# A change to a kernel

A Trainium2 kernel in raw Bass. Each change is traced through the code before it is run; then its result is given, and at the end why.

## The inputs

From the reference program:

~~~python
D_MODEL = 1024
BATCH = 1
SEQ = 2048
DEPTH = 1
CHUNK = 64
Q_BLOCK = 128
MLA_HEADS = 8
MLA_NOPE = 64
MLA_ROPE = 32
MLA_V = 64
MLA_Q_RANK = 256
MLA_KV_RANK = 128
ROPE_THETA = 10000.0
D_MLA = MLA_HEADS * MLA_V
HG_HEADS = 4
HG_DK = 128
HG_DV = 128
D_HG = HG_HEADS * HG_DV
D_MIX = D_MLA + D_HG
IN_SIZES = (MLA_Q_RANK, MLA_KV_RANK, MLA_ROPE, HG_HEADS * HG_DK, HG_HEADS * HG_DV, HG_HEADS * HG_DK, HG_HEADS * HG_DV)
IN_COLS = sum(IN_SIZES)
N_GROUPS = 4
EXPERTS_PER_GROUP = 8
N_EXPERTS = N_GROUPS * EXPERTS_PER_GROUP
TOP_K = 2
D_EXPERT = 512
MOE_BLOCK = 128
RMS_EPS = 1e-6
LN_EPS = 1e-5
ALPHA = (2.0 * DEPTH) ** 0.25
BETA = (8.0 * DEPTH) ** -0.25
kernel_name = "hybrid_mla_hgrn2_hiermoe_deepnorm"
~~~

The reference program's inputs, by name, type and shape:

~~~text
x: float32 [1, 2048, 1024]
positions: int32 [1, 2048]
w_in: float32 [1, 1024, 2464]
q_norm_g: float32 [1, 256]
w_uq: float32 [1, 256, 768]
kv_norm_g: float32 [1, 128]
w_ukv: float32 [1, 128, 1024]
mla_out_g: float32 [1, 512]
hg_lb_logits: float32 [2, 512]
hg_norm_g: float32 [1, 128]
w_out: float32 [1, 1024, 1024]
ln1_g: float32 [1, 1024]
ln1_b: float32 [1, 1024]
w_router_group: float32 [1, 1024, 4]
b_router_group: float32 [1, 4]
w_router_expert: float32 [1, 1024, 32]
b_router_expert: float32 [1, 32]
w1: float32 [1, 32, 1024, 512]
w3: float32 [1, 32, 1024, 512]
w2: float32 [1, 32, 512, 1024]
ln2_g: float32 [1, 1024]
ln2_b: float32 [1, 1024]
~~~

## The kernel

This version passes the check below. Parts that the changes do not touch are left out, as marked.

~~~python
from contextlib import ExitStack
import numpy as np
import concourse.bass as bass
from concourse import mybir
F32 = mybir.dt.float32
I32 = mybir.dt.int32
U32 = mybir.dt.uint32
F32R = mybir.dt.float32r
ALU = mybir.AluOpType
ACT = mybir.ActivationFunctionType
AX = mybir.AxisListType.X
P = 128
SEQ, DM = 2048, 1024
KT = DM // P
# ... lines 15 to 21 left out
NT = SEQ // P
# ... lines 23 to 25 left out
NB = (SEQ * 2 + NE * (P - 1)) // P
FIELD = 64
LEAST = SEQ * 2 // P
NBP = NB + 3
SPAN = 256
NS = SEQ // SPAN
C = 32
NC = SPAN // C
TAIL_AT = SEQ - SPAN
# ... lines 35 to 53 left out
        self.op, self.cell, self.sem = op, cell, sem
# ... lines 55 to 64 left out
def shape_constants():
# ... lines 66 to 79 left out
    col[:, C_PAD] = SEQ + 1 + s
# ... lines 81 to 113 left out
def phase_a(nc, t, d):
    with ExitStack() as ctx:
        sb = lambda name, shape, dt=F32: ctx.enter_context(nc.sbuf_tensor(name, shape, dt))
        sems = []
        def sem(name):
            sems.append(nc.alloc_semaphore(name))
            return sems[-1]
        psum = lambda name: ctx.enter_context(nc.psum_tensor(name, [P, 512], F32))
# ... lines 122 to 163 left out
        r_ready = sem("r_ready"); r_turned = sem("r_turned"); r_out = sem("r_out"); c_steps = sem("c_steps"); stored = sem("r_stored")
# ... lines 165 to 180 left out
        with nc.Block() as block:
            @block.sync
            def _(sp):
                def store(m):
                    sp.wait_ge(r_out, m * 2 + 2)
                    sp.dma_start(rT[:, :, bass.ds(m * SPAN, SPAN)], ot[:]).then_inc(stored, 16)
# ... lines 187 to 215 left out
                sp.dma_start(pos_i, d["positions"].broadcast_to([P, SEQ])).then_inc(pos_loaded, 16)
# ... lines 217 to 227 left out
                sp.wait_ge(stored, 16 * NS)
# ... lines 229 to 385 left out
            def _(act):
# ... lines 387 to 417 left out
                def span(m, last):
# ... lines 419 to 462 left out
                    since(act, stored, m * 16)
# ... lines 464 to 700 left out
def phase_b(nc, t, d):
    with ExitStack() as ctx:
        sb = lambda name, shape, dt=F32: ctx.enter_context(nc.sbuf_tensor(name, shape, dt))
        sem = lambda name: ctx.enter_context(nc.semaphore(name))
        psum = lambda name, n=512: ctx.enter_context(nc.psum_tensor(name, [P, n], F32))
# ... lines 706 to 708 left out
        qT = sb("qT", [P, 2, SEQ])
        kT = sb("kT", [P, 4, SEQ])
        vs = sb("v_split", [P, 3, NT, 2 * VD], F32R)
        pr = [t["krp"]] + [sb(f"pr{i}", [P, SEQ]) for i in range(3)]
# ... lines 713 to 738 left out
        with nc.Block() as block:
# ... lines 740 to 930 left out
            def _(v):
                at = slice(TAIL_AT, SEQ)
# ... lines 933 to 1053 left out
        self.eng, self.sem, self.base, self.n = eng, sem, base, 0
# ... lines 1055 to 1058 left out
def phase_c(nc, t, d):
    with ExitStack() as ctx:
        sb = lambda name, shape, dt=F32: ctx.enter_context(nc.sbuf_tensor(name, shape, dt))
        sem = lambda name: ctx.enter_context(nc.semaphore(name))
        psum = lambda name, n=512: ctx.enter_context(nc.psum_tensor(name, [P, n], F32))
        wr, rb, ga = (t[n] for n in ("wr", "rb", "ga"))
        g1 = sb("g1", [P, DM]); b1 = sb("b1", [P, DM])
        c_loaded = sem("c_loaded")
        wh = sb("wo_hi", [P, KT, DM], F32R); wl = sb("wo_lo", [P, KT, DM], F32R)
        rts = sb("rts", [P, 4, 2 * P])
        rh = sb("rts_hi", [P, 2, 4, P], F32R); rl = sb("rts_lo", [P, 2, 4, P], F32R)
        xs = sb("xs", [P, 2, DM])
# ... lines 1071 to 1075 left out
        hp = sb("hp", [P, 2, DM])
# ... lines 1077 to 1088 left out
        normed = sem("normed"); h_steps = sem("h_steps"); h_ready = sem("h_ready"); stored = [sem("h_stored0"), sem("h_stored1")]
# ... lines 1090 to 1100 left out
        zd = d["z"][0:SEQ].rearrange("(s i p) n -> s i p n", p=P, i=2)
# ... lines 1102 to 1111 left out
        with nc.Block() as block:
            @block.sync
            def _(sp):
# ... lines 1115 to 1126 left out
                sp.dma_start(g1[:], d["ln1_g"].broadcast_to([P, DM])).then_inc(g_loaded, 16)
                sp.dma_start(b1[:], d["ln1_b"].broadcast_to([P, DM])).then_inc(g_loaded, 16)
                for name in ("rows", "before", "token"):
                    sp.dma_start(t[name][:], d[name]).then_inc(r_consts, 16)
                def step(m, last):
# ... lines 1132 to 1134 left out
                    for i in range(2):
# ... lines 1136 to 1141 left out
                        sp.dma_start(hd[m, i], hp[:, i]).then_inc(stored[i], 16)
                        sp.dma_start(zd[m, i], hp[:, i]).then_inc(stored[i], 16)
# ... lines 1144 to 1146 left out
                for i in range(2):
                    sp.wait_ge(stored[i], 32 * STEPS)
# ... lines 1149 to 1284 left out
            def _(v):
# ... lines 1286 to 1303 left out
                def step(m, first, last):
# ... lines 1305 to 1312 left out
                    for i in range(2):
                        v.wait_ge(mixed, m * 2 + 1 + i)
                        v.wait_ge(x_loaded, m * 16 + 16)
                        if not first:
                            v.wait_ge(stored[i], m * 32)
# ... lines 1318 to 1369 left out
def phase_d(nc, t, d):
    with ExitStack() as ctx:
        sb = lambda name, shape, dt=F32: ctx.enter_context(nc.sbuf_tensor(name, shape, dt))
        sem = lambda name: ctx.enter_context(nc.semaphore(name))
# ... lines 1374 to 1384 left out
        rk = ctx.enter_context(nc.psum_tensor("dW", [P, 2, LATE, NE], F32))
        tk = ctx.enter_context(nc.psum_tensor("dT", [P, 512], F32))
        sh = ctx.enter_context(nc.psum_tensor("dS", [P, 512], F32))
        xr = ctx.enter_context(nc.psum_tensor("dX", [P, 512], F32))
# ... lines 1389 to 1393 left out
        with nc.Block() as block:
# ... lines 1395 to 1440 left out
                step(v.tensor_scalar(t["last"][:], bend[:, NE - 1:NE], -1.0, None, ALU.add))
# ... lines 1442 to 1490 left out
            def _(sp):
# ... lines 1492 to 1495 left out
                sp.dma_start(d["z"][SEQ:SEQ + P], d["h"][0:P]).then_inc(copied, 16)
                sp.wait_ge(copied, 16)
def phase_e(nc, t, d):
    with ExitStack() as ctx:
        sb = lambda name, shape, dt=F32: ctx.enter_context(nc.sbuf_tensor(name, shape, dt))
        sem = lambda name: ctx.enter_context(nc.semaphore(name))
        psum = lambda name, n=512: ctx.enter_context(nc.psum_tensor(name, [P, n], F32))
        class Weights:
            def __init__(self, name, k, n):
                self.src = d[name][0].rearrange("e (k p) n -> e p k n", p=P)
                self.raw = t[name + "_raw"]
                self.hi = sb(name + "_hi", [P, k, n], F32R) if name != "w2" else t["at_row"][:].rearrange("p a (k b) r -> p (a k) (b r)", k=k // 2)
                self.k = k
                self.loaded = t[name + "_loaded"]
                self.hi_ready, self.lo_ready = sem(name + "_hi_ready"), sem(name + "_lo_ready")
                self.used = sem(name + "_used")
            def words(self, o):
                return self.raw[:, bass.ds((o & 1) * self.k, self.k)]
        w1, w3, w2 = Weights("w1", KT, DE), Weights("w3", KT, DE), Weights("w2", DE // P, DM)
        idx, xg, idx_ready, gathered = t["idx"], t["xg"], t["idx_ready"], t["gathered"]
        sidx = sb("sidx", [P, 1], U32); gcol = sb("gcol", [P, 1])
        spare = t["at_tok"][:].rearrange("p k n r -> p (k n r)")
        xh, xl = (spare[:, i * DM:(i + 1) * DM].rearrange("p (k n) -> p k n", k=KT) for i in range(2))
        uh, ul = (spare[:, 2 * DM + i * DE:2 * DM + (i + 1) * DE].rearrange("p (k n) -> p k n", k=DE // P) for i in range(2))
        up = sb("up", [P, DE])
        y = sb("y", [P, DM])
        X = [psum("eX0"), psum("eX1")]; U = psum("eU"); H1 = psum("eH1"); H3 = psum("eH3"); Y = [psum("eY0"), psum("eY1")]
        x_turned = sem("xg_turned"); xh_ready = sem("xh_ready"); xl_ready = sem("xl_ready")
        silu = sem("silu_done"); gated = sem("gated"); up_turned = sem("up_turned"); uh_ready = sem("uh_ready"); ul_ready = sem("ul_ready")
        y_dve = sem("y_dve"); y_act = sem("y_act"); stored = sem("y_added"); held = t["hold_e"]; gate_ready = sem("gate_ready"); home_ready = sem("home_ready")
        def by_side(eng, b, act):
            if isinstance(b, int):
                act(b & 1)
            else:
                for side in range(2):
                    with eng.If((b & 1) == side):
                        act(side)
        four = lambda a: a.rearrange("p (k n) -> p k n", k=4)
        def cell(eng, name, b):
            low, top = {"ords": (0, NE * (FIELD ** 3 + FIELD ** 2 + FIELD + 1)), "bexp": (0, NE - 1), "last": (LEAST - 1, NB - 1)}[name]
            col = t[name][0:1, b:b + 1] if isinstance(b, int) else t[name][0:1, bass.ds(b, 1)]
            return eng.value_load(col, min_val=low, max_val=top)
        class Order:
            def __init__(self, eng, b):
                word = cell(eng, "ords", b)
                field = lambda n: (word >> (6 * n)) & (FIELD - 1)
                self.after, self.here, self.before, self.before2 = (field(n) for n in (3, 2, 1, 0))
        def blocks(eng, stage):
            last = cell(eng, "last", 0)
            stage(0)
            stage(1)
            with eng.Fori(2, NB) as b:
                with eng.If(b <= last):
                    stage(b)
            return last
        def where_new(eng, o, before, act):
            with eng.If(o > before):
                act(o, before)
        with nc.Block() as block:
            @block.sync
            def _(sp):
                def load(w, b, o, before):
                    e = cell(sp, "bexp", b)
                    def fetch(side):
                        if before is not None:
                            sp.wait_ge(w.hi_ready, before)
                        sp.dma_start(w.raw[:, side * w.k:(side + 1) * w.k].bitcast(F32),
                                     w.src[bass.ds(e, 1)].rearrange("o p k n -> p (o k) n")).then_inc(w.loaded, 16)
                    by_side(sp, o, fetch)
                def other(b, o, before, *ws):
                    where_new(sp, o, before, lambda o, before: [load(w, b, o, before) for w in ws])
                def stage(b):
                    if isinstance(b, int) and b == 0:
                        return
                    order = Order(sp, b)
                    other(b, order.here, order.before, w1, w3)
                    if not isinstance(b, int):
                        other(b - 1, order.before, order.before2, w2)
                for name, src in (("g2", "ln2_g"), ("b2", "ln2_b")):
                    sp.dma_start(t[name][:], d[src].broadcast_to([P, DM])).then_inc(t["ln2_loaded"], 16)
# ... lines 1576 to 1581 stand in the diff
                def gather(b, before):
                    if not isinstance(b, int) or b > 0:
                        pool.wait_ge(gathered, b * 16)
                    if not isinstance(b, int) or b > 1:
                        pool.wait_ge(x_turned, b * 2 - 2)
                    pool.wait_ge(idx_ready, b + 1)
                    hold(nc.gpsimd, before)
                    def fetch(side):
                        nc.gpsimd.indirect_dma_start(out=xg[:, side], out_offset=None, in_=d["h"],
                                                     in_offset=bass.IndirectOffsetOnAxis(ap=idx[:, side:side + 1], axis=0)).then_inc(gathered, 16)
                    by_side(pool, b, fetch)
                def scatter(b, before):
                    pool.wait_ge(home_ready, b + 1)
                    pool.wait_ge(y_dve, b + 1)
                    pool.wait_ge(y_act, b + 1)
                    hold(nc.gpsimd, before)
                    nc.gpsimd.indirect_dma_start(out=d["z"], out_offset=bass.IndirectOffsetOnAxis(ap=sidx[:, 0:1], axis=0),
                                                 in_=y[:], in_offset=None, compute_op=ALU.add).then_inc(stored, 16)
                def stage(b):
                    if not isinstance(b, int) or b > 1:
                        gather(b + 1, b * 2 - 1)
                        scatter(b - 2, b * 2)
                    else:
                        gather(b + 1, b + 1)
                last = blocks(pool, stage)
                scatter(last - 1, last * 2 + 1)
                scatter(last, last * 2 + 2)
                pool.wait_ge(gathered, last * 16 + 32)
                pool.wait_ge(stored, last * 16 + 16)
                hold(nc.gpsimd, last * 2 + 3)
            @block.tensor
            def _(pe):
                def turn_x(b):
                    pe.wait_ge(gathered, b * 16 + 16)
                    if not isinstance(b, int) or b > 0:
                        pe.wait_ge(xh_ready, b * 2)
                        pe.wait_ge(xl_ready, b * 2)
                    def turn(side):
                        for k in range(KT):
                            ins = pe.transpose(X[k // 4][:, (k % 4) * P:(k % 4 + 1) * P], xg[:, side, k * P:(k + 1) * P], t["ident"][:])
                            if k % 4 == 3:
                                ins.then_inc(x_turned, 1)
                    by_side(pe, b, turn)
                def first(b, o):
                    for w, H, free in ((w1, H1, silu), (w3, H3, gated)):
                        if not isinstance(b, int) or b > 0:
                            pe.wait_ge(free, b)
                        pe.wait_ge(w.hi_ready, o)
                        if w is w1:
                            pe.wait_ge(xh_ready, b * 2 + 2)
                            pe.wait_ge(xl_ready, b * 2 + 2)
                        for k in range(KT):
                            pe.matmul(H[:], xh[:, k, :], w.hi[:, k, :], start=(k == 0), stop=False)
                            pe.matmul(H[:], xl[:, k, :], w.hi[:, k, :], start=False, stop=False)
                        pe.wait_ge(w.lo_ready, o)
                        lo = w.words(o)
                        for k in range(KT):
                            ins = pe.matmul(H[:], xh[:, k, :], lo[:, k, :], start=False, stop=(k == KT - 1))
                        ins.then_inc(w.used, 1)
                def second(b, o):
                    if not isinstance(b, int) or b > 0:
                        pe.wait_ge(y_dve, b)
                        pe.wait_ge(y_act, b)
                    pe.wait_ge(uh_ready, b + 1)
                    pe.wait_ge(ul_ready, b + 1)
                    pe.wait_ge(w2.hi_ready, o)
                    K2 = DE // P
                    for half in range(2):
                        at = slice(half * 512, (half + 1) * 512)
                        for k in range(K2):
                            pe.matmul(Y[half][:], uh[:, k, :], w2.hi[:, k, at], start=(k == 0), stop=False)
                            pe.matmul(Y[half][:], ul[:, k, :], w2.hi[:, k, at], start=False, stop=False)
                    pe.wait_ge(w2.lo_ready, o)
                    lo = w2.words(o)
                    for half in range(2):
                        at = slice(half * 512, (half + 1) * 512)
                        for k in range(K2):
                            ins = pe.matmul(Y[half][:], uh[:, k, :], lo[:, k, at], start=False, stop=(k == K2 - 1))
                    ins.then_inc(w2.used, 1)
                def turn_up(b):
# ... lines 1662 to 1694 left out
            def _(act):
# ... lines 1696 to 1701 left out
                def y_part(b):
                    act.wait_ge(w2.used, b + 1)
                    act.wait_ge(gate_ready, b + 1)
                    if not isinstance(b, int) or b > 0:
                        act.wait_ge(stored, b * 16)
                    nc.scalar.activation(y[:, 512:], Y[1][:], ACT.Copy, scale=gcol[:, 0:1]).then_inc(y_act, 1)
                def stage(b):
                    later = not isinstance(b, int) or b > 0
                    order = Order(act, b)
                    act.wait_ge(w1.used, b + 1)
                    if later:
                        act.wait_ge(up_turned, b)
                    nc.scalar.activation(up[:], H1[:], ACT.Silu).then_inc(silu, 1)
                    if later:
                        split_hi(act, w2, b - 1, order.before, order.before2)
                    split_hi(act, w1, b + 1, order.after, order.here)
                    x_part(b + 1)
                    split_hi(act, w3, b + 1, order.after, order.here)
                    if later:
                        y_part(b - 1)
                    act.wait_ge(up_turned, b + 1)
                    if later:
                        act.wait_ge(w2.used, b)
                    nc.scalar.copy(uh, four(U[:])).then_inc(uh_ready, 1)
                split_hi(act, w1, 0)
                x_part(0)
                split_hi(act, w3, 0)
                last = blocks(act, stage)
                order = Order(act, last)
                split_hi(act, w2, last, order.here, order.before)
                y_part(last)
            @block.vector
            def _(v):
                def index(b):
                    if not isinstance(b, int) or b > 1:
                        v.wait_ge(gathered, b * 16 - 16)
                    v.tensor_scalar(idx[:, bass.ds(b & 1, 1)], t["tok"][:, bass.ds(b, 1)], 0.0, None, ALU.add).then_inc(idx_ready, 1)
                def x_part(b):
                    for n in range(2):
                        v.wait_ge(xh_ready, b * 2 + 1 + n)
                        v.tensor_tensor(xl[:, 4 * n:4 * n + 4, :], four(X[n][:]), xh[:, 4 * n:4 * n + 4, :].bitcast(F32),
                                        ALU.subtract).then_inc(xl_ready, 1)
                def y_part(b):
                    v.wait_ge(w2.used, b + 1)
                    if not isinstance(b, int) or b > 0:
                        v.wait_ge(stored, b * 16)
                    v.tensor_scalar(sidx[:], t["home"][:, bass.ds(b, 1)], 0.0, None, ALU.add).then_inc(home_ready, 1)
                    v.wait_ge(gate_ready, b + 1)
                    v.tensor_scalar(y[:, 0:512], Y[0][:], gcol[:, 0:1], None, ALU.mult).then_inc(y_dve, 1)
                def gate(b):
                    if not isinstance(b, int) or b > 0:
                        v.wait_ge(y_act, b)
                        v.wait_ge(y_dve, b)
                    v.tensor_scalar(gcol[:], t["share"][:, bass.ds(b, 1)], 1.0, None, ALU.mult).then_inc(gate_ready, 1)
                def stage(b):
                    later = not isinstance(b, int) or b > 0
                    order = Order(v, b)
                    index(b + 2)
                    if later:
                        gate(b - 1)
                        split_lo(v, w2, b - 1, order.before, order.before2)
                    v.wait_ge(silu, b + 1)
                    v.wait_ge(w3.used, b + 1)
                    v.tensor_tensor(up[:], up[:], H3[:], ALU.mult).then_inc(gated, 1)
                    x_part(b + 1)
                    split_lo(v, w1, b + 1, order.after, order.here)
                    if later:
                        y_part(b - 1)
                    v.wait_ge(uh_ready, b + 1)
                    v.tensor_tensor(ul, four(U[:]), uh.bitcast(F32), ALU.subtract).then_inc(ul_ready, 1)
                    split_lo(v, w3, b + 1, order.after, order.here)
                index(1)
                x_part(0)
                split_lo(v, w1, 0)
                split_lo(v, w3, 0)
                last = blocks(v, stage)
                order = Order(v, last)
                gate(last)
                split_lo(v, w2, last, order.here, order.before)
                y_part(last)
def phase_f(nc, t, d):
    with ExitStack() as ctx:
# ... lines 1784 to 1804 stand in the diff
                sp.wait_ge(stored, 16 * NT)
            @block.gpsimd
            def _(pool):
                pool.wait_ge(loaded, 32)
                for i in range(0, NT, 2):
                    pool.wait_ge(scaled, i + 1)
                    nc.gpsimd.tensor_tensor(z[:, i], z[:, i], b2[:], ALU.add).then_inc(done, 1)
            @block.scalar
            def _(act):
                def take_root(i):
                    act.wait_ge(aggr, i + 1)
                    nc.scalar.activation(sd[:, i:i + 1], mv[:, i, 1:2], ACT.Sqrt, bias=t["cols"][:, C_ZEPS:C_ZEPS + 1]).then_inc(root, 1)
                def norm(i):
                    act.wait_ge(factored, i * 2 + 2)
                    nc.scalar.activation(z[:, i], z[:, i], ACT.Identity, scale=rstd[:, i:i + 1], bias=nmr[:, i:i + 1]).then_inc(normed, 1)
                def add_up(i):
                    act.wait_ge(z_loaded[i], 16)
                    if i > 1:
                        act.wait_ge(sums, i - 1)
                    nc.scalar.activation(junk[:], z[:, i], ACT.Copy, accum_out=s1[:, i:i + 1]).then_inc(sums, 1)
                    act.wait_ge(sums, i)
                    nc.scalar.activation(junk[:], z[:, i], ACT.Square, accum_out=s2[:, i:i + 1]).then_inc(sums, 1)
                add_up(1)
                take_root(0)
                take_root(1)
                for i in range(0, NT, 2):
                    norm(i)
                    if i + 2 < NT:
                        add_up(i + 3)
                        take_root(i + 2)
                    norm(i + 1)
                    if i + 2 < NT:
                        take_root(i + 3)
            @block.vector
            def _(v):
                hold = Hold("memset", t["cell"], held_v)
                def moment(i):
                    mean, var = mv[:, i, 0:1], mv[:, i, 1:2]
                    v.wait_ge(sums, i + 1)
                    v.tensor_scalar(mean, s1[:, i:i + 1], 1.0 / DM, None, ALU.mult).then_inc(moments, 1)
                    v.wait_ge(moments, i)
                    v.tensor_scalar(s1[:, i:i + 1], mean, mean, None, ALU.mult).then_inc(moments, 1)
                    v.wait_ge(moments, i + 1)
                    v.tensor_scalar(var, s2[:, i:i + 1], 1.0 / DM, s1[:, i:i + 1], ALU.mult, ALU.subtract).then_inc(aggr, 1)
                def measure(i):
                    if odd(i):
                        return moment(i)
                    v.wait_ge(z_loaded[i], 16)
                    for half in range(2):
                        v.bn_stats(st[:, i, half], z[:, i, half * 512:(half + 1) * 512]).then_inc(stats, 1)
                    v.wait_ge(stats, i + 2)
                    hold(v, i // 2)
                    v.bn_aggr(mv[:, i], st[:, i]).then_inc(aggr, 1)
                def factors(i):
                    v.wait_ge(root, i + 1)
                    v.reciprocal(rstd[:, i:i + 1], sd[:, i:i + 1]).then_inc(factored, 1)
                    v.wait_ge(factored, i * 2 + 1)
                    v.tensor_scalar(nmr[:, i:i + 1], mv[:, i, 0:1], rstd[:, i:i + 1], -1.0, ALU.mult, ALU.mult).then_inc(factored, 1)
                def gain(i):
                    v.wait_ge(normed, i + 1)
                    v.tensor_tensor(z[:, i], z[:, i], g2[:], ALU.mult).then_inc(scaled, 1)
                    if odd(i):
                        v.wait_ge(scaled, i + 1)
                        v.tensor_tensor(z[:, i], z[:, i], b2[:], ALU.add).then_inc(done_dve, 1)
                v.wait_ge(loaded, 32)
                measure(0)
                moment(1)
                factors(0)
                factors(1)
                for i in range(0, NT, 2):
                    gain(i)
                    if i + 2 < NT:
                        measure(i + 2)
                        moment(i + 3)
                        factors(i + 2)
                    gain(i + 1)
                    if i + 2 < NT:
                        factors(i + 3)
def build(nc, d):
    with ExitStack() as ctx:
        t = {}
        def keep(ctx, name, shape, dt=F32):
            t[name] = ctx.enter_context(nc.sbuf_tensor(name, shape, dt))
        for name in ("ident", "fold", "causal", "ones"):
            keep(ctx, name, [P, P])
        keep(ctx, "stack", [P, VD])
        keep(ctx, "cols", [P, 8])
        keep(ctx, "cell", [P, 8])
        keep(ctx, "lg", [P, NT, NG + NE])
        t["w_in_loaded"] = [ctx.enter_context(nc.semaphore(f"w_in_loaded{i}")) for i in range(len(W_PARTS) + 2)]
        t["x_loaded"] = ctx.enter_context(nc.semaphore("x_loaded"))
        with ExitStack() as attn:
            part = [P, KT, D_HG]
            with ExitStack() as early:
                for name in ("wi_lo", "wi_hi", "wq_lo"):
                    keep(early, name, part, F32R)
            keep(attn, "cqn", [P, 2, SEQ])
            for name in ("ckvn", "krp", "trig", "turns"):
                keep(attn, name, [P, SEQ])
            t["late_raw"] = t["turns"][:, 0:3 * SPAN].rearrange("p (n s) -> p n s", n=3)
            t["late_root"] = t["turns"][:, 3 * SPAN:5 * SPAN].rearrange("p (n s) -> p n s", n=2)
            for name, n in (("gq", 2), ("gkv", 1)):
                keep(attn, name, [P, n])
            with ExitStack() as proj:
                with ExitStack() as early:
                    for name in ("wq_hi", "wg_lo", "wg_hi"):
                        keep(early, name, part, F32R)
                keep(proj, "pos_i", [P, 2, SEQ], I32)
                keep(proj, "xT1_hi", [P, KT, SPAN], F32R)
                keep(proj, "xT1_lo", [P, KT, SPAN], F32R)
                for name, n in (("cqr", 3), ("csq", 3), ("crs", 2)):
                    keep(proj, name, [P, 2, n, SPAN])
                for name in ("wf_lo", "wf_hi"):
                    keep(proj, name, part, F32R)
                t["w_lo"] = {w: t[f"w{w}_lo"] for w in "fiqg"}
                t["w_hi"] = {w: t[f"w{w}_hi"] for w in "fiqg"}
                t["restart"] = t["lg"][:].rearrange("p a b -> p (a b)")[:, SPAN:2 * SPAN]
                keep(proj, "xt", [P, 2, DM])
                for name, n in (("ghg", 1), ("lb", HG), ("oml", HG), ("noml", HG)):
                    keep(proj, name, [P, n])
                phase_a(nc, t, d)
            phase_b(nc, t, d)
        route_and_experts(nc, t, d)
def route_and_experts(nc, t, d):
    with ExitStack() as ctx:
        def keep(ctx, name, shape, dt=F32):
            t[name] = ctx.enter_context(nc.sbuf_tensor(name, shape, dt))
        for name, dt in (("share", F32), ("home", I32), ("tok", I32), ("bexp", I32), ("ords", I32)):
            keep(ctx, name, [P, NBP], dt)
        keep(ctx, "last", [P, 1], I32)
        keep(ctx, "idx", [P, 2], U32)
        for name in ("ln2_loaded", "idx_ready", "gathered", "hold_e", "w1_loaded", "w3_loaded", "w2_loaded"):
            t[name] = ctx.enter_context(nc.semaphore(name))
        for name, shape in (("rows", [3 * NE + P]), ("before", [P]), ("token", [NT]), ("carry", [NE]), ("gexp", [NT, NG]), ("de", [NT]),
                            ("oh", [2, NT, NE]), ("q", [2, NT]), ("wr", [KT, NG + NE]), ("rb", [NG + NE]), ("ga", [4])):
            keep(ctx, name, [P] + shape)
        for name in ("at_row", "at_tok"):
            keep(ctx, name, [P, 2, NT, P], F32R)
# ... lines 1943 to 1948 stand in the diff
            keep(experts, "xg", [P, 2, DM])
            phase_d(nc, t, d)
            phase_e(nc, t, d)
        phase_f(nc, t, d)
INPUTS = ("x", "positions", "w_in", "q_norm_g", "w_uq", "kv_norm_g", "w_ukv", "mla_out_g", "hg_lb_logits", "hg_norm_g",
          "w_out", "ln1_g", "ln1_b", "w_router", "b_router", "w1", "w3", "w2", "ln2_g", "ln2_b")
SCRATCH = (("xT", (NS, 2, P, KT, SPAN), F32), ("rT", (D_HG, SEQ), F32), ("a", (SEQ, HEADS * VD), F32), ("h", (SEQ, DM), F32), ("z", (SEQ + P, DM), F32))
def kernel(**inputs):
    import concourse.bacc as bacc
    from concourse.bass_utils import run_bass_kernel_spmd as run
    laid = lay_out(inputs)
    arrays = {n: laid[n] for n in INPUTS}
    arrays.update(shape_constants())
    arrays = {"in_" + n: np.ascontiguousarray(a) for n, a in arrays.items()}
    nc = bacc.Bacc("TRN2", target_bir_lowering=False, num_devices=1)
    d = {n[3:]: nc.dram_tensor(n, a.shape, mybir.dt.from_np(a.dtype), kind="ExternalInput").ap() for n, a in arrays.items()}
    for name, shape, dt in SCRATCH:
        d[name] = nc.dram_tensor("scratch_" + name, shape, dt, kind="Internal").ap()
    d["out"] = nc.dram_tensor("out", (1, SEQ, DM), F32, kind="ExternalOutput").ap()
    build(nc, d)
    r = run(nc, [arrays], core_ids=[0])
    return r.results[0]["out"]
~~~

## The check

Each version is built for the chip and then run in the instruction-level simulator with its race detector on. The run must end, and the outputs must be finite and agree with the reference within bounds. A version can fail by a data race, a semaphore race, a deadlock, NaN or inf, wrong values, a read of memory that it has not written, or a refusal by the build. The simulator fills memory that was never written with NaN and refuses most reads of bytes that still belong to an earlier tile.

## Change 1, to the kernel above

~~~diff
--- before.py
+++ after.py
@@ -1576,6 +1576,9 @@
                 last = blocks(sp, stage)
                 order = Order(sp, last)
                 other(last, order.here, order.before, w2)
+                sp.wait_ge(stored, last * 16 + 16)
+                for i in range(NT):
+                    sp.dma_start(t["fz"][:, i], d["z"][i * P:(i + 1) * P]).then_inc(t["z_loaded"][i], 16)
             @block.gpsimd
             def _(pool):
                 hold = Hold("add", t["cell"], held)
@@ -1784,21 +1787,18 @@
         sb = lambda name, shape, dt=F32: ctx.enter_context(nc.sbuf_tensor(name, shape, dt))
         sem = lambda name: ctx.enter_context(nc.semaphore(name))
         g2, b2, loaded = t["g2"], t["b2"], t["ln2_loaded"]
-        z = sb("fz", [P, NT, DM])
+        z = sb("fz_kept", [P, NT, DM])
         st = sb("fst", [P, NT, 2, 6]); mv = sb("fmv", [P, NT, 2]); sd = sb("fsd", [P, NT]); rstd = sb("frstd", [P, NT]); nmr = sb("fnmr", [P, NT])
         junk = sb("fjunk", [P, DM]); s1 = sb("fs1", [P, NT]); s2 = sb("fs2", [P, NT])
         odd = lambda i: i % 2 == 1
         sums = sem("f_sums"); moments = sem("f_moments"); done_dve = sem("f_done_dve")
-        z_loaded = [sem(f"f_z{i}") for i in range(NT)]
+        z_loaded = t["z_loaded"]
         stats = sem("f_stats"); aggr = sem("f_aggr"); root = sem("f_root"); factored = sem("f_factored")
         normed = sem("f_normed"); scaled = sem("f_scaled"); done = sem("f_done"); stored = sem("f_stored"); held_v = sem("hold_fv")
-        zd = d["z"][0:SEQ].rearrange("(i p) n -> i p n", p=P)
         od = d["out"][0].rearrange("(i p) n -> i p n", p=P)
         with nc.Block() as block:
             @block.sync
             def _(sp):
-                for i in range(NT):
-                    sp.dma_start(z[:, i], zd[i]).then_inc(z_loaded[i], 16)
                 for i in range(NT):
                     sp.wait_ge(done_dve if odd(i) else done, i // 2 + 1)
                     sp.dma_start(od[i], z[:, i]).then_inc(stored, 16)
@@ -1943,6 +1943,9 @@
         phase_c(nc, t, d)
         for name in ("g2", "b2"):
             keep(ctx, name, [P, DM])
+        t["z_loaded"] = [ctx.enter_context(nc.semaphore(f"f_z{i}")) for i in range(NT)]
+        with ExitStack() as norm:
+            keep(norm, "fz", [P, NT, DM])
         with ExitStack() as experts:
             for name, k, n in (("w1", KT, DE), ("w3", KT, DE), ("w2", DE // P, DM)):
                 keep(experts, name + "_raw", [P, 2 * k, n], F32R)
~~~

### Trace

1. The hunks, in order.
   - Hunk 1: SP in `phase_e` gains `wait_ge(stored, last * 16 + 16)` and 16 DMAs from `d["z"]` to `t["fz"][:, i]`, each adding 16 to `t["z_loaded"][i]`.
   - Hunk 2: `phase_f` renames its z tensor `fz_kept`, takes `z_loaded` from `t`, and drops `zd` and its 16 loads.
   - Hunk 3: after `phase_c`, 16 semaphores `f_z{i}` are kept on `ctx`. `fz` `[P, NT, DM]` is allocated on stack `norm`, which closes at once, before the `experts` allocations.

2. Which bytes does `fz` cover? It takes 16 * 1024 * 4 = 65,536 bytes per partition. After it is freed, `w1_raw` `[P, 16, 512]` takes 32,768, `w3_raw` another 32,768, and `w2_raw` `[P, 8, 1024]` 32,768; `xg` follows. With stack placement `fz` covers exactly `w1_raw` and `w3_raw`, and neither `w2_raw` nor `xg`. The new DMAs therefore overwrite live names, so ordering decides.

3. Has every scatter ended at the new wait? `blocks` runs stages 0, 1, and 2 to `last`. Stage b scatters b - 2, and the tail scatters `last - 1` and `last`. For last = 31 that makes 32 scatters, 512 increments, and the wait is 31 * 16 + 16 = 512. For last = 62 it is 63 scatters and 1008. Only the full total satisfies the wait, so no mix of partial DMA completions can pass it. The reads of z rows 0 to 2047 follow all accumulating writes.

4. Can a PE read of `w1_raw` or `w3_raw` remain? `first` reads `w.words(o)` before the matmul that raises `w.used`. Scatter(last) waits `y_dve >= last + 1` and `y_act >= last + 1`; both sides wait `w2.used >= last + 1`. ACT `up` for the last block waits `w1.used`, and DVE `up` waits `w3.used >= b + 1` before the `gated` increment; the w2 product depends on `up`. The Trainium skill's TensorE page says matmuls start and complete in program order, which covers earlier blocks too.

5. Do the splits remain? PE waits on `hi_ready` and `lo_ready` of w1 and w3 before using each expert, so ACT's reads and DVE's in-place writes end earlier. At stage `last`, `split_hi` and `split_lo` are called for b + 1 with `order.after, order.here`. Would a new ordinal there touch raw? SP's stages load ordinals only up to stage `last`, so a new ordinal at that point would wait for a load that never comes. The helper bodies are left out; the printed calls give no split without a load.

6. Extra work for block last + 1: the gather writes `xg`, PE transposes `xg`, and ACT and DVE `x_part` write in `at_tok`. None lies in the 64 KiB of `fz`. SP's last w2 load goes to `w2_raw`, also outside it. SP's older w1 and w3 loads precede their splits through `loaded`, hence precede the new DMAs.

7. Is `fz` usable after its stack closes? `wq_hi` and `wg_lo` are kept on a closed `early` stack and put into `t["w_lo"]` and `t["w_hi"]` for `phase_a`, so a handle outlives its reservation. Both DMA sides are `[128, 1024]` F32, and SP reaches DRAM and SBUF. Full-tile loads need no cast.

8. Who writes what `fz_kept` reads? The write is under `fz`, the read under another name. At its allocation the live set is `ctx` with `g2` and `b2`, as at `fz`; `experts` and `phase_e` are closed. `fz_kept` is the first tensor `phase_f` allocates, with the same size, so deterministic placement gives the same address. `fst` and later names begin 65,536 bytes above it and are not targets of DMAs still in flight.

9. Can the DMAs outlive the `phase_e` block? They can, but `z_loaded` is on `ctx`, and the first users, `measure(i)` and `add_up(i)`, wait for 16. `gain`, `norm` and the output DMA follow those. Each semaphore has one DMA, so 16 is its full completion. `ln2_loaded` carries loads from `phase_e` to `phase_f` in the same way. Its 16 semaphores move earlier; the printed `phase_e` semaphores number in the tens, below the 256 on the core, of which some are reserved.

10. Does the SP wait close a cycle? SP has already issued its last `other(last, ..., w2)`, which is what scatter(last) needs. Nothing on the pool, PE, ACT or DVE waits for `z_loaded` in `phase_e`. No cycle forms.

11. The riskiest access is the DMA into bytes of `w1_raw` and `w3_raw`; it is closed by `sp.wait_ge(stored, last * 16 + 16)` with the `w2.used` chain. A smaller risk is the handover of bytes from `fz` to `fz_kept`, which rests on equal placement. The forecast is a pass.

Verdict before the run: it passes the check (chance of passing: 85 in 100).

### Result

The version read memory that it had not written, or went out of bounds.

~~~text
RuntimeError: Attempt to read data for sbuf tensor fz_kept (id: 178) accessed memory that's potentially conflicting with
  - fz (line 1931, 
~~~

## Trying a fix

The message refuses a read made under `fz_kept` (id 178), because its bytes conflict with `fz`. Line 1931 belongs to `fz`: it is the `t[name] = ...` line of `keep` in `route_and_experts`. The rest of the message is cut. Hunk 1 loads all 16 tiles through `t["fz"]`, while `z = sb("fz_kept", [P, NT, DM])` makes every reader in `phase_f` use another tensor, which no instruction has written before `bn_stats` and `add_up` read it. Step 8 of the trace took equal placement as enough; the check also asks whose tensor wrote the bytes. The renamed line set it off. Writer and readers need one handle, and the 65,536 bytes must stay reserved so that `fst` and later tensors do not land there. Holding `fz` open through `experts` would instead put it beside the weight buffers. No other printed name has this split.

~~~diff
--- before.py
+++ after.py
@@ -1788,5 +1788,6 @@
         sem = lambda name: ctx.enter_context(nc.semaphore(name))
         g2, b2, loaded = t["g2"], t["b2"], t["ln2_loaded"]
-        z = sb("fz_kept", [P, NT, DM])
+        sb("fz_kept", [P, NT, DM])
+        z = t["fz"]
         st = sb("fst", [P, NT, 2, 6]); mv = sb("fmv", [P, NT, 2]); sd = sb("fsd", [P, NT]); rstd = sb("frstd", [P, NT]); nmr = sb("fnmr", [P, NT])
         junk = sb("fjunk", [P, DM]); s1 = sb("fs1", [P, NT]); s2 = sb("fs2", [P, NT])
~~~

Loads, statistics, in-place updates and output DMAs now all name `fz`, and each first read still waits for `z_loaded[i]` to reach 16. The unused `fz_kept` keeps the same 65,536 bytes reserved, so the space total does not change. The remaining risk is a fault that the refused read hid, later in `phase_f`; the wait on all scatters should order the loads against the last uses of `w1_raw` or `w3_raw`. A pass is likely. Chance of passing: 89 in 100.

The patched version passed the check.

The run confirms that one handle for loads and readers satisfies the check; it was not run on a chip. The patch quiets the check while the program moves the same bytes as before. It adds no order and gives up no part of the early loads. `fz_kept` stays only as a reservation; that it keeps later tensors off the rows was not tested alone. The reservation could also be made in `route_and_experts`, just before `phase_f`.

## Why change 1 failed

The rule that decides is the checker's: it refuses most reads of bytes that still belong to an earlier tile, this one included. It stands in the check's description. Before the change, `phase_f` loaded and read its rows through one tensor, so writer and reader had the same name.

Both names are allocated with the same size and with `g2` and `b2` as the latest live tensors, so stack placement gives them the same address. By the code a chip would then find the loaded rows there, and only the checker objects. The addresses are not printed.

The trace in hindsight. Step 8 went wrong. It asked "Who writes what `fz_kept` reads?", answered "The write is under `fz`, the read under another name", and then closed on "deterministic placement gives the same address". It assumed that equal bytes satisfy the checker. The check's text and the diff, which removes the loads that would have written `fz_kept`, together showed the failure before the run.

Step 7's precedent does not support the handover. `wq_hi` and `wg_lo` are handed to `phase_a` through their own handles after the `early` stack closes, and the lines that use them are left out; that suggests a freed handle remains usable, not that a second tensor inherits its contents. Step 11 repeated the error by ranking the handover as the smaller risk.

The recounts hold: 65,536 bytes for `fz`, 32,768 each for `w1_raw` and `w3_raw`, and 512 or 1008 for the wait at last = 31 or 62. The patched version's pass showed no second fault behind the first, in line with the ordering argued in steps 3 and 4.

To carry over. When a load moves ahead of a phase and its destination is reallocated under a new name, check that the first read uses the handle that was written. An equal address places the data where the read looks, and the semaphores order it, but neither satisfies this simulator's ownership check.
